# A change to a kernel

A Trainium2 kernel in raw Bass. Each change is traced through the code before it is run; then its result is given, and at the end why.

## The inputs

From the reference program:

~~~python
D_MODEL = 1024
BATCH = 1
SEQ = 512
DEPTH = 2
N_EVEN = (DEPTH + 1) // 2
N_ODD = DEPTH // 2
EPS = 1e-6
S5_WIDTH = D_MODEL // 2
S5_GROUP = 16
S5_GROUPS = S5_WIDTH // S5_GROUP
S5_STATE = 64
HG_WIDTH = D_MODEL - S5_WIDTH
HG_HEAD_DIM = 128
HG_HEADS = HG_WIDTH // HG_HEAD_DIM
HG_CHUNK = 32
EVEN_IN = S5_WIDTH + 4 * HG_WIDTH
HEAD_DIM = 64
N_Q_HEADS = D_MODEL // HEAD_DIM
N_KV_HEADS = max(1, N_Q_HEADS // 8)
GQA_GROUP = N_Q_HEADS // N_KV_HEADS
Q_WIDTH = N_Q_HEADS * HEAD_DIM
KV_WIDTH = N_KV_HEADS * HEAD_DIM
WINDOW = 128
ATT_BLOCK = 128
N_GROUPS = 4
EXPERTS_PER_GROUP = 4
N_EXPERTS = N_GROUPS * EXPERTS_PER_GROUP
TOP_K = 2
D_EXPERT = D_MODEL // 4
kernel_name = "hybrid_s5_hgrn2_swa_hmoe"
~~~

The reference program's inputs, by name, type and shape:

~~~text
x: float32 [1, 512, 1024]
even_mix_norm: float32 [1, 1024]
even_in_proj: float32 [1, 1024, 2560]
s5_lambda_re: float32 [1, 32, 64]
s5_lambda_im: float32 [1, 32, 64]
s5_log_step: float32 [1, 32]
s5_b_re: float32 [1, 32, 64, 16]
s5_b_im: float32 [1, 32, 64, 16]
s5_c_re: float32 [1, 32, 16, 64]
s5_c_im: float32 [1, 32, 16, 64]
s5_d: float32 [1, 512]
s5_glu_w: float32 [1, 512, 512]
hgrn_lower_bounds: float32 [3, 512]
hgrn_o_norm: float32 [1, 128]
even_out_proj: float32 [1, 1024, 1024]
odd_mix_norm: float32 [1, 1024]
odd_wqkv: float32 [1, 1024, 1280]
odd_q_norm: float32 [1, 64]
odd_k_norm: float32 [1, 64]
odd_sinks: float32 [1, 16]
odd_out_proj: float32 [1, 1024, 1024]
moe_norm: float32 [2, 1024]
moe_router_group: float32 [2, 1024, 4]
moe_router_group_bias: float32 [2, 4]
moe_router_expert: float32 [2, 1024, 16]
moe_router_expert_bias: float32 [2, 16]
moe_w_gate: float32 [2, 16, 1024, 256]
moe_w_up: float32 [2, 16, 1024, 256]
moe_w_down: float32 [2, 16, 256, 1024]
~~~

## The kernel

This version passes the check below. Parts that the changes do not touch are left out, as marked.

~~~python
import math
import concourse.bass as bass
from concourse import mybir
from contextlib import ExitStack
P = 128
SEQ, D = 512, 1024
TT, KD = SEQ // P, D // P
PAIRS = 16
STEP = 4
NSTEP = SEQ // STEP
HEADS, CH = 4, 32
NCHUNK = SEQ // CH
NQ, HD, WIN = 16, 64, 128
QW = NQ * HD
NG, EPG = 4, 4
NE = NG * EPG
# ... lines 17 to 29 left out
OVER_TILES = NE * (OVER // P)
EPS = 1e-6
def columns(widths):
    at, out = 0, {}
    for name, w in widths:
        out[name] = (at, at + w)
# ... lines 36 to 42 stand in the diff
                          ("router0", KD * 20), ("router1", KD * 20), ("bias0", 20), ("bias1", 20),
                          ("b_re", PAIRS * 32), ("b_im", PAIRS * 32), ("o_gain", 128), ("q_gain", HD),
                          ("k_gain", HD), ("sinks", NQ)])
FIRST_PARAM = PARAM["router0"][0]
# ... lines 47 to 54 left out
def trunk(nc, x_d, stream_d, cread_d, const_d, param_d, gains_d, out_d):
# ... lines 56 to 58 left out
    with ctx:
        def sb(name, n, dt=f32):
            return ctx.enter_context(nc.sbuf_tensor(name, [P, n], dt))
        def sem(name):
            return ctx.enter_context(nc.semaphore(name))
        def cut(t, at, *dims):
            n = math.prod(dims)
            v = t[:, at:at + n]
            if len(dims) == 2:
                v = v.rearrange("p (a b) -> p a b", b=dims[1])
            if len(dims) == 3:
                v = v.rearrange("p (a b c) -> p a b c", b=dims[1], c=dims[2])
            if len(dims) == 4:
                v = v.rearrange("p (a b c d) -> p a b c d", b=dims[1], c=dims[2], d=dims[3])
            return v
        ring = sb("ring", RING * SLOT)
        x_t = sb("x", TT * D)
        const, param = sb("const", N_CONST), sb("param", N_PARAM)
        small = sb("small", 1064)
        rows32, over32 = sb("rows32", NE, i32), sb("over32", 2 * OVER_TILES, i32)
        row_now, flag32 = sb("row_now", 1, i32), sb("flag32", 2, i32)
        with ExitStack() as plain:
            xs_t, hT_t, arena = [plain.enter_context(nc.sbuf_tensor(name, [P, n], f32))
                                 for name, n in (("xs", TT * D), ("hT", KD * SEQ), ("arena", 23552))]
        f32r = mybir.dt.float32r
        left_hi, left_lo = cut(sb("left_hi", KD * SEQ, f32r), 0, KD, 512), cut(sb("left_lo", KD * SEQ, f32r), 0, KD, 512)
        sb("kept0", 2048)
        w_hi1, w_lo1 = sb("w_hi1", SLOT, f32r), sb("w_lo1", SLOT, f32r)
# ... lines 87 to 92 stand in the diff
        low_flat = left_lo.rearrange("p k n -> p (k n)")
        hid_hi, hid_lo = [cut(low_flat, 2560 + 256 * i, 2, 128) for i in range(2)]
        PS = ctx.enter_context(nc.psum_tensor("PS", [P, 8, 512], f32))
        def con(name):
            return const[:, CONST[name][0]:CONST[name][1]]
        def par(name):
            return param[:, PARAM[name][0]:PARAM[name][1]]
        x, xs, hT = cut(x_t, 0, TT, D), cut(xs_t, 0, TT, D), cut(hT_t, 0, KD, SEQ)
        ident = con("ident")
        rows_d = nc.dram_tensor("rows", [SEQ, D], f32)
        sums_d = nc.dram_tensor("sums", [SEQ, D], f32)
        uT = cut(arena, 0, 4, 512)
        taps = cut(arena, 2048, 4, STEP, 128)
        in_re, in_im = cut(arena, 7168, STEP - 1, 512), cut(arena, 8704, STEP - 1, 512)
        in_b = arena[:, 4096:4608], arena[:, 6656:7168]
        in_tmp, read_tmp = arena[:, 4608:6144], arena[:, 20480:22528]
        inT = cut(arena, 11264, STEP, 2, 4, 128)
        read_re, read_nim = cut(arena, 15360, STEP + 1, 512), cut(arena, 17920, STEP + 1, 512)
        fT, qT0 = cut(arena, 7168, HEADS, 512), cut(arena, 9216, HEADS, 512)
        v_tm, g_tm = cut(arena, 11264, TT, 512), cut(arena, 13312, TT, 512)
        catT = cut(arena, 15360, KD, 512)
        cosT, nsinT = xs_t[:, 0:2048], xs_t[:, 2048:4096]
        parts = [[arena[:, 20480 + 512 * i:20992 + 512 * i] for i in range(4)],
                 [arena[:, 4608 + 512 * i:5120 + 512 * i] for i in range(4)]]
        xs5 = [(arena[:, 22528:23040], arena[:, 23040:23552]), (arena[:, 4096:4608], arena[:, 6656:7168])]
        keep_k = cut(arena, 4608, HEADS, 512)
        qe1, ke2, ke3 = cut(hT_t, 0, HEADS, 512), cut(hT_t, 2048, HEADS, 512), cut(xs_t, 0, HEADS, 512)
        q_masked = [arena[:, 2048:4608], arena[:, 17408:19968]]
        scores = [cut(arena, 19968 + 512 * i, 4, 128) for i in range(2)]
        ke3_tm = [cut(arena, 20992 + 512 * i, 4, 128) for i in range(2)]
        sq0 = arena[:, 21504:21504 + 2048]
        state = [cut(arena, 0, 15, 128), cut(xs_t, 2048, 15, 128)]
        o_all = qe1
        decay = cut(small, 1000, HEADS, NCHUNK)
        sq1 = arena[:, 0:QW]
        kn, vpad = cut(arena, 1280, TT, 128), cut(arena, 1792, 5, 2, 128)
        qT1, kT1 = cut(arena, 3072, 8, 512), arena[:, 7168:7168 + 640]
        probs = [cut(arena, 7808 + 2048 * i, 8, 256) for i in range(2)]
        probsT = [cut(arena, 11904 + 2048 * i, 4, 512) for i in range(2)]
        qn = cut(xs_t, 0, TT, QW)
        xrow = [arena[:, 1024 * i:1024 * (i + 1)] for i in range(2)]
        xT, hidT = cut(arena, 2048, KD, 128), cut(arena, 4608, 2, 128)
        yrow = [hT_t[:, 1024 * i:1024 * (i + 1)] for i in range(2)]
        gate_s, hid = hT_t[:, 2048:2304], hT_t[:, 2304:2560]
# ... lines 137 to 149 stand in the diff
        picks, taken = ro(2, TT, 16), ro(TT, 16)
        assert at_route[0] <= 22528, at_route[0]
        at = [0]
        def sm(*dims):
            v = cut(small, at[0], *dims)
# ... lines 155 to 157 left out
        ssq, std, rstd = sm(TT), sm(TT), sm(TT)
# ... lines 159 to 165 left out
        w_pair, w_rows, over_weights = sm(2, TT), sm(NE), sm(OVER_TILES)
# ... lines 167 to 175 left out
        const_in, param_in, cread_in = sem("const_in"), sem("param_in"), sem("cread_in")
        const_rest, param_rest = sem("const_rest"), sem("param_rest")
        x_in = [sem(f"x_in{i}") for i in range(TT)]
        slot_full = [sem(f"slot_full{i}") for i in range(RING)]
        slot_free = sem("slot_free")
        consts_set = sem("consts_set")
        std_done, rstd_done, xs_done = sem("std_done"), sem("rstd_done"), sem("xs_done")
        turned_psum, hT_done = sem("turned_psum"), sem("hT_done")
        turns_done, trig_done, coefs_done, bT_psum, bT_done = (sem("turns_done"), sem("trig_done"), sem("coefs_done"),
                                                               sem("bT_psum"), sem("bT_done"))
        lbsub = sem("lbsub")
# ... lines 187 to 189 left out
        u_psum, u_done, proj_psum, proj_done = sem("u_psum"), sem("u_done"), sem("proj_psum"), sem("proj_done")
        taps_psum, taps_done = sem("taps_psum"), sem("taps_done")
        bu_done, prod_done, state_done = sem("bu_done"), sem("prod_done"), sem("state_done")
        y_used, y_sum, gelu_done, glu_psum, glu_sig, a_done = (sem("y_used"), sem("y_sum"), sem("gelu_done"),
                                                               sem("glu_psum"), sem("glu_sig"), sem("a_done"))
        hg_act, hg_dve, hg_sub, hg_zero = sem("hg_act"), sem("hg_dve"), sem("hg_sub"), sem("hg_zero")
        keep_done, sum_done = sem("keep_done"), sem("sum_done")
        sc_psum, sc_done, ktr_psum, ktm_done, inc_psum, st_done, qm_done, o_psum, o_out = [
            sem(n) for n in ("sc_psum", "sc_done", "ktr_psum", "ktm_done", "inc_psum", "st_done", "qm_done", "o_psum", "o_out")]
        osq_done, ostd_done, on_done, otr_psum = [
            sem(n) for n in ("osq_done", "ostd_done", "on_done", "otr_psum")]
        mix_psum, mix_done = sem("mix_psum"), sem("mix_done")
        left_hi_done, left_lo_done = sem("left_hi_done"), sem("left_lo_done")
        w_hi_done, w_lo_done, w_used = sem("w_hi_done"), sem("w_lo_done"), sem("w_used")
        at_zero, qkv_psum, sqa_done, qstd_s, qkn_done, ss_a = [
            sem(n) for n in ("at_zero", "qkv_psum", "sqa_done", "qstd_s", "qkn_done", "ss_a")]
        qtr_psum, qT_done = sem("qtr_psum"), sem("qT_done")
        s_psum, s_biased, m_done, p_exp, p_norm, p_norm_odd, pt_psum, pt_done, att_psum, att_done = [
            sem(n) for n in ("s_psum", "s_biased", "m_done", "p_exp", "p_norm", "p_norm_odd", "pt_psum", "pt_done", "att_psum", "att_done")]
        tok_psum, tok_even, tok_odd = sem("tok_psum"), sem("tok_even"), sem("tok_odd")
        logit_psum, logit_read, gaps_done, exps_done, mask_done, rank_psum, hot_done, list_psum, route_done = [
            sem(n) for n in ("logit_psum", "logit_read", "gaps_done", "exps_done", "mask_done", "rank_psum", "hot_done", "list_psum",
                             "route_done")]
        flags_done, flag_psum, flag_set = sem("flags_done"), sem("flag_psum"), sem("flag_set")
        rows_in, got_row = sem("rows_in"), [sem(f"got_row{i}") for i in range(2)]
        xT_psum, xT_hi_done, xT_done, silu_done, hid_done, hidT_psum, hidT_hi_done, hidT_done, yrow_done = [
# ... lines 216 to 222 stand in the diff
                for layer in range(2)]
        block = ctx.enter_context(nc.Block())
        def slot(i):
# ... lines 226 to 246 left out
        def _(sp):
            for tt in range(TT):
                sp.dma_start(x[:, tt, :], x_d[tt * P:(tt + 1) * P, :]).then_inc(x_in[tt], 16)
# ... lines 250 to 262 left out
        def _(pool):
            nc.gpsimd.memset(eps_t, EPS).then_inc(consts_set, 1)
            nc.gpsimd.memset(half_pi, math.pi / 2).then_inc(consts_set, 1)
            def exact_exp(out, z, k, r, t):
# ... lines 267 to 271 left out
                ts(k, k, MAGIC, None, ALU.subtract)
# ... lines 273 to 302 left out
            nc.gpsimd.tensor_scalar(t0, t0, MAGIC, None, ALU.subtract)
            pool.drain()
            nc.gpsimd.tensor_tensor(turn, t3, t0, ALU.subtract).then_inc(turns_done, 1)
# ... lines 306 to 313 left out
            nc.gpsimd.tensor_scalar(t0, t0, MAGIC, None, ALU.subtract)
            pool.drain()
            nc.gpsimd.tensor_tensor(t3, t3, t0, ALU.subtract)
# ... lines 317 to 319 left out
            nc.gpsimd.tensor_scalar(turn_hi, t0, MAGIC12, None, ALU.subtract)
            pool.drain()
            nc.gpsimd.tensor_tensor(turn_lo, t3, turn_hi, ALU.subtract)
# ... lines 323 to 325 left out
            at_step = con("time")[:, 0:NSTEP].unsqueeze(1).to_broadcast([P, PAIRS, NSTEP])
            nc.gpsimd.tensor_tensor(cosT.rearrange("p (i c) -> p i c", c=NSTEP), at_step,
                                    turn_hi.unsqueeze(2).to_broadcast([P, PAIRS, NSTEP]), ALU.mult).then_inc(turns_done, 1)
            f4 = fT.rearrange("p h (c j) -> p h c j", j=CH)
            def differences(h):
                pool.wait_ge(sum_done, h + 1)
                shape = [P, NCHUNK, CH]
                nc.gpsimd.tensor_tensor(ke2[:, h, :].rearrange("p (c j) -> p c j", j=CH), f4[:, h, :, :],
                                        f4[:, h, :, CH // 2 - 1:CH // 2].to_broadcast(shape), ALU.subtract).then_inc(hg_sub, 1)
                nc.gpsimd.tensor_tensor(ke3[:, h, :].rearrange("p (c j) -> p c j", j=CH),
                                        f4[:, h, :, CH - 1:CH].to_broadcast(shape), f4[:, h, :, :], ALU.subtract)\
                    .then_inc(hg_sub, 1)
            pool.wait_ge(y_used, 4)
            nc.gpsimd.memset(arena[:, 19968:20992], 0.0).then_inc(hg_zero, 1)
# ... lines 340 to 346 left out
            differences(3)
            pool.wait_ge(proj_done, 16)
            nc.gpsimd.tensor_tensor(cut(arena, 13312, 16, 128), cut(arena, 13312, 16, 128),
                                    par("o_gain").unsqueeze(1).to_broadcast([P, 16, 128]), ALU.mult).then_inc(hg_zero, 1)
# ... lines 351 to 363 stand in the diff
                return pool.indirect_dma_start(xrow[j], None, rows_d[:, :], bass.IndirectOffsetOnAxis(index, 0),
                                               bounds_check=SEQ - 1, oob_is_err=False)
            def store(layer, j, index):
                return pool.indirect_dma_start((sums_d, out_d)[layer][:, :], bass.IndirectOffsetOnAxis(index, 0), yrow[j], None,
# ... lines 368 to 387 left out
            def experts_over(layer):
# ... lines 389 to 409 left out
                    with pool.Fori(1, NE - 1) as e:
                        expert(e, e * 3 + (s0 - 1), e * 3 + (s0 + 4))
                    expert(NE - 1, s0 + 3 * NE - 4, s0 + 3 * NE - 1)
# ... lines 413 to 419 stand in the diff
            nc.gpsimd.tensor_tensor(w_lo[0], slot(OUT1), w_hi[0], ALU.subtract).then_inc(w_lo_done, 1)
            for u in range(8):
                pool.wait_ge(m_done, 2 * (u + 1))
                pr = probs[u % 2].rearrange("p (j v) k -> p j v k", v=2)[:, :, 0, :]
                inverse = asum[u % 2].rearrange("p (j v) -> p j v", v=2)[:, :, 0:1].to_broadcast([P, 4, 256])
# ... lines 425 to 430 left out
        def _(act):
# ... lines 432 to 441 left out
            def deviation(occ, tt, squares):
                act.activation(squares[:, tt, :], x[:, tt, :], ACT.Square, accum_out=ssq[:, tt:tt + 1])
                act.drain()
                act.activation(std[:, tt:tt + 1], ssq[:, tt:tt + 1], ACT.Sqrt, bias=eps_t, scale=1.0 / D).then_inc(std_done, 1)
# ... lines 446 to 455 stand in the diff
                        act.activation(xs[:, tt - 1, :], x[:, tt - 1, :], ACT.Copy, scale=rstd[:, tt - 1:tt]).then_inc(xs_done, 1)
            def expert_hi(layer, m, it=0):
                i, pair = EXP0[layer] + m, (m + 2) % 3
# ... lines 459 to 466 left out
            def token_turns(layer):
                act.dma_start(gain_row, gains_d[layer, :, :]).then_inc(param_rest, 16)
# ... lines 469 to 471 left out
                for tt in range(TT + 1):
                    if tt < TT:
                        act.wait_ge(mix_done, 8 * layer + TT + tt + 1)
                        deviation(2 * layer + 1, tt, rows)
# ... lines 476 to 484 left out
            act.dma_start(param[:, FIRST_PARAM:], param_d[:, FIRST_PARAM:]).then_inc(param_rest, 16)
# ... lines 486 to 622 left out
                        act.activation(yrow[0], PS[:, 4:6, :].rearrange("p a b -> p (a b)"), ACT.Copy).then_inc(s["yrow"], 1)
                    act.wait_ge(s["stored"], 16 * OVER_TILES)
                if_over(act, layer, body)
            def load_sums():
# ... lines 627 to 633 stand in the diff
            load_sums()
            norm(2)
            act.wait_ge(at_zero, 1)
            for tt in range(TT):
# ... lines 638 to 642 left out
                act.activation(arena[:, 1024:1152], PS[:, b + 2, 0:128], ACT.Square).then_inc(sqa_done, 1)
# ... lines 644 to 677 left out
        def _(dve):
            V = nc.vector
            def tt_(out, a, b, op):
                return V.tensor_tensor(out, a, b, op)
            def ts(out, a, s1, op0, s2=None, op1=None):
                return V.tensor_scalar(out, a, s1, s2, op0, op1) if op1 is not None else V.tensor_scalar(out, a, s1, None, op0)
            def stt(out, a, s, b, op0, op1):
                return V.scalar_tensor_tensor(out, a, s, b, op0, op1)
            def inverse(occ, tt):
                dve.wait_ge(std_done, TT * occ + tt + 1)
                V.reciprocal(rstd[:, tt:tt + 1], std[:, tt:tt + 1]).then_inc(rstd_done, 1)
            def scaled(mixer, tt):
                for b in range(2):
                    dve.wait_ge(turned_psum, 2 * (TT * mixer + tt) + b + 1)
                    tt_(hT[:, 4 * b:4 * b + 4, tt * 128:tt * 128 + 128], PS[:, b, :].rearrange("p (a b) -> p a b", b=128),
                        par(f"gain{2 * mixer}")[:, 4 * b:4 * b + 4].unsqueeze(2).to_broadcast([P, 4, 128]), ALU.mult)\
# ... lines 694 to 700 left out
            def weights_lo(layer, s):
                dve.wait_ge(w_hi_done, HELD * layer + s + 1)
                tt_(w_lo[s % 2], slot((OUT0, OUT1)[layer] + s), w_hi[s % 2], ALU.subtract).then_inc(w_lo_done, 1)
# ... lines 704 to 710 left out
            V.reciprocal(inv_den, t4)
            def expert_lo(layer, m, it=0):
                i, pair = EXP0[layer] + m, (m + 2) % 3
                dve.wait_ge(w_hi_done, it * 6 + held(layer, m))
                tt_(w_lo[pair], slot(i), w_hi[pair], ALU.subtract).then_inc(w_lo_done, 1)
# ... lines 716 to 720 left out
            tt_(lbexp, raw, lbmax.unsqueeze(1).to_broadcast([P, 3, HEADS]), ALU.subtract).then_inc(lbsub, 1)
# ... lines 722 to 727 left out
            ts(t4, pw_re[:, 0, :], 1.0, ALU.subtract)
# ... lines 729 to 736 left out
            tt_(z_im, z_im, m1, ALU.subtract)
# ... lines 738 to 741 left out
            dve.wait_ge(param_rest, 16)
            br = par("b_re").rearrange("p (a b) -> p a b", b=32)
            bi = par("b_im").rearrange("p (a b) -> p a b", b=32)
            zr32 = z_re.unsqueeze(2).to_broadcast([P, PAIRS, 32])
            zi32 = z_im.unsqueeze(2).to_broadcast([P, PAIRS, 32])
# ... lines 747 to 753 left out
            tt_(b_re, b_re, tmp[0], ALU.subtract)
            tt_(b_im, b_im, tmp[1], ALU.add)
            def power(n, k, count):
# ... lines 757 to 759 left out
                ar, ai = (v.unsqueeze(1).to_broadcast([P, count, PAIRS]) for v in (ar, ai))
# ... lines 761 to 765 left out
                tt_(pw_re[:, to, :], m[0], m[1], ALU.subtract)
# ... lines 767 to 770 left out
            def grown(base, re, im, tmp, count, op_re, op_im):
                shape = [P, count, PAIRS, 32]
                a_re, a_im = (v[:, 0:count, :].unsqueeze(3).to_broadcast(shape) for v in (pw_re, pw_im))
                out_re, out_im = (v.rearrange("p k (a b) -> p k a b", b=32) for v in (re, im))
                in0_re, in0_im = (v.rearrange("p (a b) -> p a b", b=32).unsqueeze(1).to_broadcast(shape) for v in base)
# ... lines 776 to 785 left out
            grown(in_b, in_re, in_im, in_tmp, STEP - 1, ALU.subtract, ALU.add).then_inc(coefs_done, 1)
# ... lines 787 to 799 left out
            stt(cosT, nsinT, MAGIC, cosT, ALU.subtract, ALU.subtract).then_inc(coefs_done, 1)
# ... lines 801 to 803 left out
            grown((read_re[:, 0, :], read_nim[:, 0, :]), read_re[:, 1:, :], read_nim[:, 1:, :], read_tmp, STEP, ALU.add, ALU.subtract).then_inc(coefs_done, 1)
# ... lines 805 to 817 left out
            def expand_taps():
                dve.wait_ge(taps_psum, 1)
                for b in range(4):
                    ins = tt_(taps[:, b, :, :].rearrange("p k (q h) -> p k q h", h=32),
                              PS[:, 4, 128 * b:128 * b + 128].rearrange("p (k h) -> p k h", h=32).unsqueeze(2)
                              .to_broadcast([P, STEP, 4, 32]),
                              con("pair_diag").unsqueeze(1).unsqueeze(3).to_broadcast([P, STEP, 4, 32]), ALU.mult)
                ins.then_inc(taps_done, 1)
            def products_in(b):
                c, ns, q = cosT[:, 512 * b:512 * b + 512], nsinT[:, 512 * b:512 * b + 512], parts[b % 2]
# ... lines 828 to 837 left out
                tt_(q[0], q[0], q[1], ALU.subtract)
                tt_(q[2], q[2], q[3], ALU.add)
                dve.drain()
            def scan_and_products(b):
                c, ns, q = cosT[:, 512 * b:512 * b + 512], nsinT[:, 512 * b:512 * b + 512], parts[b % 2]
                re, im = xs5[b % 2]
                for j in range(4):
                    m = mag_step[:, 4 * b + j:4 * b + j + 1].to_broadcast([P, NSTEP])
                    for z in (q[0], q[2]):
                        V.tensor_tensor_scan(z[:, 128 * j:128 * j + 128], m, z[:, 128 * j:128 * j + 128], 0.0, ALU.mult, ALU.add)
# ... lines 848 to 856 left out
                tt_(im, im, q[3], ALU.subtract).then_inc(state_done, 1)
            def skip(b):
                dve.wait_ge(y_used, b + 1)
                stt(uT[:, b, :], uT[:, b, :], par("d_skip")[:, b:b + 1], PS[:, 4 + b % 2, :], ALU.mult, ALU.add)\
# ... lines 861 to 867 left out
            def summed_logs(h):
                dve.wait_ge(hg_act, 2)
                V.tensor_tensor_scan(fT[:, h, :], con("chunk_reset"), fT[:, h, :], 0.0, ALU.mult, ALU.add).then_inc(sum_done, 1)
# ... lines 871 to 905 left out
            def causal(h):
                dve.wait_ge(sc_psum, h + 1)
                for blk in range(4):
                    ins = V.copy_predicated(scores[h % 2][:, blk, :], con("chunk_causal").bitcast(i32),
                                            PS[:, h % 2, blk * 128:blk * 128 + 128])
                ins.then_inc(sc_done, 1)
            def states(h):
# ... lines 913 to 918 left out
                V.tensor_copy(st[:, 0, :], PS[:, 3, 0:128])
                for c in range(1, NCHUNK - 1):
                    dve.drain()
                    ins = stt(st[:, c, :], st[:, c - 1, :], decay[:, h, c:c + 1],
# ... lines 923 to 936 left out
            V.reduce_sum(ossq, sq0.rearrange("p (a b) -> p a b", b=128), AX.X).then_inc(osq_done, 1)
            dve.wait_ge(ostd_done, 1)
            V.reciprocal(ostd, ostd)
            dve.drain()
            o16 = cut(hT_t, 0, 16, 128)
            tt_(o16, o16, ostd.unsqueeze(2).to_broadcast([P, 16, 128]), ALU.mult)
# ... lines 943 to 953 left out
            for b in range(4):
                dve.wait_ge(left_hi_done, b + 1)
                tt_(left_lo[:, 4 + b, :], catT[:, b, :], left_hi[:, b, :], ALU.subtract).then_inc(left_lo_done, 1)
            for h in range(HEADS):
                dve.wait_ge(left_hi_done, 4 + h + 1)
                tt_(left_lo[:, h, :], PS[:, 2 + h % 2, :], left_hi[:, 4 + h, :], ALU.subtract).then_inc(left_lo_done, 1)
            weights_lo(0, 1)
            def residual(layer):
                def second_half(tt):
# ... lines 963 to 966 left out
                    V.tensor_copy(tokT[tt % 2][:, 4:8, :], PS[:, 1, :].rearrange("p (a b) -> p a b", b=128)).then_inc(tok_odd, 1)
                def logits(tt):
                    dve.wait_ge(logit_psum, TT * layer + tt + 1)
# ... lines 970 to 975 stand in the diff
                    tt_(xv, xv, PS[:, 4 + tt, :], ALU.add).then_inc(mix_done, 1)
                weights_lo(layer, 2)
                for tt in range(TT):
                    add(0, tt)
                weights_lo(layer, 3)
                expert_lo(layer, 0)
                for tt in range(TT + 2):
                    if tt < TT:
                        add(1, tt)
# ... lines 985 to 990 stand in the diff
                listed = PS[:, 3, 128:128 + NE]
                ts(absent, listed, 0.5, ALU.is_lt, 2.0e6, ALU.mult)
                dve.drain()
                return stt(into, absent, -1.0, listed, ALU.add, ALU.add)
            def hot_ranks():
                return tt_(rank_hot, con("time")[:, 0:128].unsqueeze(1).to_broadcast([P, 2 * TT, 128]),
                           ranks.unsqueeze(2).to_broadcast([P, 2 * TT, 128]), ALU.is_equal)
            def route(layer):
                def first_max(values, n, most, place, scratch, hot):
                    iota = con("iota4").unsqueeze(1).to_broadcast([P, n, 4])
                    V.reduce_max(most, values, AX.X)
                    dve.drain()
                    tt_(scratch, values, most.unsqueeze(2).to_broadcast([P, n, 4]), ALU.is_lt)
                    dve.drain()
                    stt(scratch, scratch, 64.0, iota, ALU.mult, ALU.add)
                    dve.drain()
                    V.tensor_reduce(place, scratch, AX.X, ALU.min)
                    dve.drain()
                    tt_(hot, iota, place.unsqueeze(2).to_broadcast([P, n, 4]), ALU.is_equal)
# ... lines 1010 to 1016 left out
                stt(tiles4(rest), tiles5(first_hot)[:, :, 1:5, :], -3.0e38, tiles5(logit)[:, :, 1:5, :], ALU.mult, ALU.add)
                group_hot = tiles5(first_hot)[:, :, 0, :]
                group16 = group_hot.unsqueeze(3).to_broadcast([P, TT, 4, 4])
                tt_(picks[:, 0, :, :].rearrange("p t (g e) -> p t g e", e=4), tiles5(first_hot)[:, :, 1:5, :], group16, ALU.mult)
                dve.drain()
                first_max(rest, TT * 4, top2, top2_at, below2, second_hot)
                tt_(picks[:, 1, :, :].rearrange("p t (g e) -> p t g e", e=4), tiles4(second_hot), group16, ALU.mult)
                dve.drain()
# ... lines 1025 to 1031 stand in the diff
                tt_(picked_rank.rearrange("p (a t) e -> p a t e", a=2), picks,
                    PS[:, 3, 0:64].rearrange("p (t e) -> p t e", e=16).unsqueeze(1).to_broadcast([P, 2, TT, 16]), ALU.mult)
                dve.drain()
                V.reduce_sum(ranks, picked_rank, AX.X)
                dve.drain()
                hot_ranks().then_inc(hot_done, 1)
                tt_(gap4, gap4, group_hot, ALU.mult)
                ts(beyond, ranks, float(CAP), ALU.is_ge)
# ... lines 1040 to 1046 stand in the diff
                V.reduce_sum(gate_sum, group_exp, AX.X)
                ts(pair_sum, gap, 1.0, ALU.add)
                dve.drain()
                tt_(gate_sum, gate_sum, pair_sum, ALU.mult)
                dve.drain()
                V.reciprocal(w_pair[:, 0, :], gate_sum)
# ... lines 1053 to 1061 stand in the diff
                V.tensor_copy(flag32[:, 0:1], PS[:, 2, 0:1]).then_inc(flag_set, 1)
            def experts(layer):
                base = layer * NE
                def row_los(j, n):
                    dve.wait_ge(xT_hi_done, n + 1)
                    tt_(row_lo[j], PS[:, 0:2, :].rearrange("p a (b c) -> p (a b) c", c=128), row_hi[j], ALU.subtract)\
                        .then_inc(xT_done, 1)
                def gated(n, e):
                    dve.wait_ge(silu_done, n + 1)
                    stt(hid, gate_s, w_rows[:, bass.ds(e, 1)], PS[:, 2, FE:2 * FE], ALU.mult, ALU.mult).then_inc(hid_done, 1)
                def hidden_los(n):
                    dve.wait_ge(hidT_hi_done, n + 1)
                    tt_(hid_lo, PS[:, 3, 0:256].rearrange("p (a b) -> p a b", b=128), hid_hi, ALU.subtract).then_inc(hidT_done, 1)
                def step(e, it=0):
                    hidden_los(it * 2 + (base + e))
                    expert_lo(layer, down_slot(e), it)
                    expert_lo(layer, gate_slot(e + 2), it)
                    gated(it * 2 + (base + e + 1), it * 2 + (e + 1))
# ... lines 1080 to 1085 stand in the diff
                step(0)
                step(1)
                with dve.Fori(0, NE // 2 - 2) as it:
                    for j in range(2):
                        step(2 + j, it)
                hidden_los(base + NE - 2)
                expert_lo(layer, down_slot(NE - 2))
                expert_lo(layer, down_slot(NE - 1))
                gated(base + NE - 1, NE - 1)
                hidden_los(base + NE - 1)
            def experts_over(layer):
                def body(s):
                    for r in range(OVER // P):
                        ts(ranks, ranks, float(P), ALU.subtract)
# ... lines 1100 to 1102 left out
                        V.tensor_copy(over_weights.rearrange("p (e r) -> p e r", r=OVER // P)[:, :, r], PS[:, 3, 144:144 + NE])
# ... lines 1104 to 1108 left out
                    with dve.Fori(0, OVER_TILES) as q:
                        dve.wait_ge(s["xT_psum"], q + 1)
                        V.tensor_copy(xT, PS[:, 0:2, :].rearrange("p a (b c) -> p (a b) c", c=128)).then_inc(s["xT"], 1)
                        dve.wait_ge(s["silu"], q + 1)
                        stt(hid, gate_s, over_weights[:, bass.ds(q, 1)], PS[:, 2, FE:2 * FE], ALU.mult, ALU.mult).then_inc(s["hid"], 1)
                        dve.wait_ge(s["hidT_psum"], q + 1)
                        V.tensor_copy(hidT, PS[:, 3, 0:256].rearrange("p (a b) -> p a b", b=128)).then_inc(s["hidT"], 1)
# ... lines 1116 to 1126 left out
            for tt in range(TT):
                if tt in (1, 2):
                    heads_out(tt - 1, (0, 1, 0), V.tensor_copy, dve)
                b = 2 + 3 * (tt % 2)
                dve.wait_ge(sqa_done, tt + 1)
                V.reduce_sum(qss, arena[:, 0:1152].rearrange("p (a b) -> p a b", b=HD), AX.X).then_inc(ss_a, 1)
                dve.wait_ge(qstd_s, tt + 1)
                V.reciprocal(qstd, qstd)
                dve.drain()
                qv = qn[:, tt, :].rearrange("p (a b) -> p a b", b=HD)
                tt_(qv, PS[:, b:b + 2, :].rearrange("p a (c d) -> p (a c) d", d=HD),
                    qstd[:, 0:16].unsqueeze(2).to_broadcast([P, 16, HD]), ALU.mult)
                kv = kn[:, tt, :].rearrange("p (a b) -> p a b", b=HD)
                tt_(kv, PS[:, b + 2, 0:128].rearrange("p (c d) -> p c d", d=HD),
                    qstd[:, 16:18].unsqueeze(2).to_broadcast([P, 2, HD]), ALU.mult)
                dve.drain()
                tt_(qv, qv, kq_gain.unsqueeze(1).to_broadcast([P, 16, HD]), ALU.mult)
                tt_(kv, kv, par("k_gain").unsqueeze(1).to_broadcast([P, 2, HD]), ALU.mult).then_inc(qkn_done, 1)
            def biased(u):
# ... lines 1146 to 1149 left out
                table = con("dist_first") if n == 0 else con("dist")
                for t in range(2):
                    dve.wait_ge(s_psum, 2 * u + t + 1)
                    for j in (2 * t, 2 * t + 1):
                        for kv in range(2):
                            head = 8 * kv + 4 * jq + j
                            ins = stt(pr[:, 2 * j + kv, :], table, con("slope")[:, head:head + 1],
# ... lines 1157 to 1161 left out
                V.reduce_max(m, pr, AX.X)
# ... lines 1163 to 1166 left out
                tt_(ane[u % 2].rearrange("p (j v) -> p j v", v=2), sink, m2, ALU.subtract)
                dve.drain()
                ts(m, m, -1.0, ALU.mult).then_inc(m_done, 1)
            def summed(u):
# ... lines 1171 to 1173 left out
                V.reciprocal(asum[u % 2], asum[u % 2]).then_inc(m_done, 1)
            def attended(u):
                n, jq = u // 2, u % 2
                dve.wait_ge(att_done, u + 1)
                tt_(left_lo[:, 4 * jq:4 * jq + 4, n * 128:n * 128 + 128], PS[:, 4, :].rearrange("p (a b) -> p a b", b=128),
                    left_hi[:, 4 * jq:4 * jq + 4, n * 128:n * 128 + 128], ALU.subtract).then_inc(left_lo_done, 1)
# ... lines 1180 to 1191 left out
        def _(pe):
            mm = nc.tensor.matmul
# ... lines 1194 to 1219 left out
            for cb in range(4):
                if cb >= 2:
                    pe.wait_ge(u_done, cb - 1)
                for k in range(KD):
                    ins = mm(PS[:, 2 + cb % 2, :], k512(k // 4)[:, k % 4, cb * 128:cb * 128 + 128], hT[:, k, :],
# ... lines 1225 to 1322 left out
            def head_scores(h):
# ... lines 1324 to 1326 left out
                for blk in range(4):
                    m = slice(blk * 128, blk * 128 + 128)
                    ins = mm(PS[:, h % 2, m], ke2[:, h, m], qe1[:, h, m], start=True, stop=True)
# ... lines 1330 to 1337 left out
            def head_increments(h):
# ... lines 1339 to 1344 left out
                for c in range(NCHUNK - 1):
                    r = slice(32 * (c % 4), 32 * (c % 4) + 32)
                    ins = mm(PS[:, 3 + c % 4, (c // 4) * 128:(c // 4) * 128 + 128], ke3_tm[h % 2][r, c // 4, :],
                             v_tm[r, c // 4, h * 128:h * 128 + 128], start=True, stop=True, tile_position=(32 * (c % 4), 0))
                ins.then_inc(inc_psum, 1)
            def head_out(h):
# ... lines 1351 to 1355 left out
                for blk in range(4):
                    out = PS[:, 7, blk * 128:blk * 128 + 128]
                    mm(out, scores[h % 2][:, blk, :], v_tm[:, blk, h * 128:h * 128 + 128], start=True, stop=False)
                    for r in range(4):
                        if 4 * blk + r == 0:
                            continue
                        ins = mm(out, q_masked[h % 2][:, 640 * blk + 128 * r:640 * blk + 128 * r + 128],
# ... lines 1363 to 1375 left out
            for b in range(4):
                for k in range(4):
                    ins = mm(PS[:, (0, 1, 4, 5)[b], :], k512(GLU0)[:, k, b * 128:b * 128 + 128], catT[:, k, :], start=k == 0, stop=k == 3)
# ... lines 1379 to 1392 left out
            def out_proj(layer, lo_place, lefts):
# ... lines 1394 to 1405 left out
                def logits(tt):
# ... lines 1407 to 1411 left out
                    for k in range(KD):
                        ins = mm(PS[:, 2 + tt % 2, 0:20], tokT[tt % 2][:, k, :], w[:, k, :], start=k == 0, stop=k == KD - 1)
                    ins.then_inc(logit_psum, 1)
                def products(s, tt):
                    m = slice(tt * 128, tt * 128 + 128)
                    for q in range(4):
# ... lines 1418 to 1420 left out
                        for n, (a, b) in enumerate(((hi, w[0]), (hi, w[1]), (lo, w[0]))):
                            ins = mm(PS[:, 4 + tt, :], a, b, start=k == 0 and n == 0, stop=k == KD - 1 and n == 2)
# ... lines 1423 to 1442 left out
            def route(layer):
                pe.wait_ge(mask_done, layer + 1)
                mm(PS[:, 3, 0:64], con("before"), taken.rearrange("p t e -> p (t e)"), start=True, stop=False)
                for t in range(TT - 1):
                    ins = mm(PS[:, 3, 16 * (t + 1):64].rearrange("p (t e) -> p t e", e=16), con("ones"),
                             taken[:, t:t + 1, :].to_broadcast([P, TT - 1 - t, 16]), start=False, stop=t == TT - 2)
                ins.then_inc(rank_psum, 1)
                pe.wait_ge(hot_done, layer + 1)
                lists(128, row_values).then_inc(list_psum, 1)
                pe.wait_ge(flags_done, layer + 1)
                mm(PS[:, 2, 0:1], con("ones"), flag_f, start=True, stop=True).then_inc(flag_psum, 1)
                pe.wait_ge(weighed, layer + 1)
# ... lines 1455 to 1463 stand in the diff
                def row_turns(j, n, got):
                    pe.wait_ge(got_row[j], got)
                    if not isinstance(n, int) or n >= 1:
# ... lines 1467 to 1470 left out
                def gate_up(half, e, it=0):
# ... lines 1472 to 1479 left out
                    for q in range(4):
# ... lines 1481 to 1483 left out
                        for t, (a, b) in enumerate(((hi, w[0]), (hi, w[1]), (lo, w[0]))):
                            ins = mm(PS[:, 2, :], a, b, start=k == 0 and t == 0, stop=k == KD - 1 and t == 2)
# ... lines 1486 to 1493 left out
                def down(e, it=0):
# ... lines 1495 to 1501 left out
                    for half in range(2):
                        for k in range(2):
                            at = k * D + half * 512
                            w = [v[pair][:, at:at + 512] for v in (w_hi, w_lo)]
                            for t, (a, b) in enumerate(((hid_hi[:, k, :], w[0]), (hid_hi[:, k, :], w[1]), (hid_lo[:, k, :], w[0]))):
                                ins = mm(PS[:, 4 + half, :], a, b, start=k == 0 and t == 0, stop=k == 1 and t == 2)
# ... lines 1508 to 1527 left out
            def experts_over(layer):
                def body(s):
                    for r in range(OVER // P):
                        pe.wait_ge(s["hot"], r + 1)
                        lists(128, row_values)
                        lists(144, weight_values).then_inc(s["list_psum"], 1)
                    with pe.Fori(0, NE) as e:
                        for r in range(OVER // P):
# ... lines 1536 to 1543 left out
                            for k in range(KD):
                                ins = mm(PS[:, 2, :], xT[:, k, :], over_w[:, 512 * k:512 * k + 512], start=k == 0, stop=k == KD - 1)
# ... lines 1546 to 1551 left out
                            for half in range(2):
                                for k in range(2):
                                    at = 2 * SLOT + k * D + half * 512
                                    ins = mm(PS[:, 4 + half, :], hidT[:, k, :], over_w[:, at:at + 512], start=k == 0, stop=k == 1)
# ... lines 1556 to 1562 left out
            def project(tt):
# ... lines 1564 to 1567 left out
                for part in range(3):
                    n = 512 if part < 2 else 256
                    for k in range(KD):
# ... lines 1571 to 1574 left out
                        ins = mm(PS[:, b + part, 0:n], hT[:, k, tt * 128:tt * 128 + 128], w, start=k == 0, stop=k == KD - 1)
# ... lines 1576 to 1592 left out
            def att_scores(u):
                n, jq = u // 2, u % 2
                for t in range(2):
                    if u >= 1:
                        pe.wait_ge(s_biased, 2 * u + t - 1)
                    for j in (2 * t, 2 * t + 1):
                        for kv in range(2):
                            d = slice(64 * kv, 64 * kv + 64)
                            ins = mm(PS[:, 2 * t + kv, (j % 2) * 256:(j % 2) * 256 + 256],
# ... lines 1602 to 1621 left out
            for u in range(8):
# ... lines 1623 to 1635 left out
                for b in range(4):
                    pe.wait_ge(pt_done, 4 * u + b + 1)
                    ins = mm(PS[:, 4, :], vpad[:, n + b % 2, b // 2, :], probsT[u % 2][:, b, :], start=b == 0, stop=b == 3)
# ... lines 1639 to 1643 left out
def laid_out(i):
    import numpy as np
    f = {k: np.asarray(v) for k, v in i.items()}
    def rows(w, k):
        return w.reshape(k, P, -1).transpose(1, 0, 2)
    stream = np.zeros((N_SLOTS, P, SLOT), np.float32)
# ... lines 1650 to 1654 left out
    for s, c in enumerate((0, 2, 1, 3, 4)):
        put(2 * s, rows(w_in[:, 512 * c:512 * (c + 1)], KD))
    put(GLU0, rows(f["s5_glu_w"][0], 4))
    def halves(w):
        return rows(w, KD).reshape(P, KD, 2, 512).transpose(0, 2, 1, 3)
# ... lines 1660 to 1662 left out
    put(QKV0, rows(q[:, :512], KD))
    put(QKV0 + 2, rows(q[:, 512:], KD))
    put(QKV0 + 4, rows(qkv[:, QW:], KD))
    put(OUT1, halves(f["odd_out_proj"][0].reshape(2, 8, HD, D).transpose(1, 0, 2, 3).reshape(QW, D)))
    for layer in range(2):
        for e in range(NE):
            at, own = EXP0[layer], e % NG * EPG + e // NG
            gu = np.concatenate([f["moe_w_gate"][layer, own], f["moe_w_up"][layer, own]], 1)
            put(at + gate_slot(e), rows(gu, KD))
            put(at + down_slot(e), rows(f["moe_w_down"][layer, own], 2))
    param = np.zeros((P, N_PARAM), np.float32)
# ... lines 1674 to 1678 left out
    for layer in range(2):
        w = np.concatenate([f["moe_router_group"][layer], f["moe_router_expert"][layer]], 1)
        setp(f"router{layer}", rows(w, KD))
        setp(f"bias{layer}", np.concatenate([f["moe_router_group_bias"][layer], f["moe_router_expert_bias"][layer]]))
    setp("lam_re", f["s5_lambda_re"][0].reshape(PAIRS, P).T)
    setp("lam_im", f["s5_lambda_im"][0].reshape(PAIRS, P).T)
    setp("log_step", np.repeat(f["s5_log_step"][0].reshape(PAIRS, 2), 64, axis=1).T)
    for name in ("b_re", "b_im"):
        b = f["s5_" + name][0].reshape(PAIRS, 2, 64, 16)
        v = np.zeros((2, 64, PAIRS, 2, 16), np.float32)
# ... lines 1689 to 1697 left out
    cread = np.zeros((2, 64, 2, PAIRS, 2, 16), np.float32)
# ... lines 1699 to 1704 left out
    const = np.zeros((P, N_CONST), np.float32)
    def setc(name, v):
        a, b = CONST[name]
        const[:, a:b] = v
    p, c = np.arange(P)[:, None], np.arange(512)[None, :]
    setc("ident", np.eye(P))
    setc("time", c)
    far = np.float32(1.0e30)
    dist = p - c[:, :256] + P
    inside = (dist >= 0) & (dist < WIN)
    setc("dist", np.where(inside, dist, far))
    setc("dist_first", np.where(inside & (c[:, :256] >= P), dist, far))
    setc("chunk_causal", (p // CH == c[:, :P] // CH) & (p <= c[:, :P]))
    setc("chunk_reset", c % CH != 0)
    setc("before", p < c[:, :P])
# ... lines 1720 to 1726 stand in the diff
    return {"x_in": f["x"][0], "stream": stream, "cread": cread, "const_in": const, "param_in": param, "gains": gains}
def kernel(**inputs):
    import numpy as np
# ... lines 1730 to 1733 left out
    for name, a in laid_out(inputs).items():
        arrays[name] = np.ascontiguousarray(a)
# ... lines 1736 to 1740 left out
~~~

## The check

Each version is built for the chip and then run in the instruction-level simulator with its race detector on. The run must end, and the outputs must be finite and agree with the reference within bounds. A version can fail by a data race, a semaphore race, a deadlock, NaN or inf, wrong values, a read of memory that it has not written, or a refusal by the build. The simulator fills memory that was never written with NaN and refuses most reads of bytes that still belong to an earlier tile.

## Change 1, to the kernel above

~~~diff
--- before.py
+++ after.py
@@ -36,7 +36,7 @@
         at += w
     return out, at
 CONST, N_CONST = columns([("ident", 128), ("time", 512), ("dist_first", 256), ("dist", 256), ("chunk_causal", 128),
-                          ("chunk_reset", 512), ("before", 128), ("ones", 128), ("iota4", 4), ("row_of", 2 * TT),
+                          ("chunk_reset", 512), ("before", 128), ("ones", 128), ("iota4", 4), ("row_of", 4 * TT),
                           ("slope", NQ), ("pair_diag", 4)])
 PARAM, N_PARAM = columns([("gain0", KD), ("gain1", KD), ("gain2", KD), ("gain3", KD), ("lam_re", PAIRS),
                           ("lam_im", PAIRS), ("log_step", PAIRS), ("d_skip", 4), ("bounds", 3 * HEADS),
@@ -87,6 +87,12 @@
         sb("kept1", 13312 - 2048 - 2 * SLOT)
         w_hi2, w_lo2 = sb("w_hi2", SLOT, f32r), sb("w_lo2", SLOT, f32r)
         w_hi0, w_lo0 = sb("w_hi0", SLOT, f32r), sb("w_lo0", SLOT, f32r)
+        sb("kept2", 22528 - 21504)
+        bf16 = mybir.dt.bfloat16
+        rank_hot = cut(sb("rank_hot", 2 * TT * P, bf16), 0, 2 * TT, P)
+        row_values, weight_values = [sb(name, n * 2 * TT * NE, bf16)[:, :].rearrange("p (k n e) -> p k n e", n=2 * TT, e=NE)
+                                     for name, n in (("row_values", 2), ("weight_values", 3))]
+        w_split = sb("w_split", 3 * 2 * TT, bf16)
         w_hi, w_lo = [w_hi0[:, :], w_hi1[:, :], w_hi2[:, :]], [w_lo0[:, :], w_lo1[:, :], w_lo2[:, :]]
         left_flat = left_hi.rearrange("p k n -> p (k n)")
         row_hi, row_lo = [[cut(left_flat, 1024 * (2 * i + j), KD, 128) for j in range(2)] for i in range(2)]
@@ -137,13 +143,11 @@
         over_w = arena[:, 15104:15104 + 3 * SLOT]
         tokT = [cut(arena, 11264 + 1024 * i, KD, 128) for i in range(2)]
         rows, gain_row = cut(arena, 6144, TT, D), arena[:, 10240:11264]
-        rank_hot = cut(arena, 22528, 2 * TT, 128)
         at_route = [21504]
         def ro(*dims):
             v = cut(arena, at_route[0], *dims)
             at_route[0] += math.prod(dims)
             return v
-        row_values, weight_values = ro(2 * TT, 16), ro(2 * TT, 16)
         logit, below, first_hot = ro(TT * 5, 4), ro(TT * 5, 4), ro(TT * 5, 4)
         top, top_at, top2, top2_at = ro(TT * 5), ro(TT * 5), ro(TT * 4), ro(TT * 4)
         rest, below2, second_hot = ro(TT * 4, 4), ro(TT * 4, 4), ro(TT * 4, 4)
@@ -216,7 +220,7 @@
             sem(n) for n in ("xT_psum", "xT_hi_done", "xT_done", "silu_done", "hid_done", "hidT_psum", "hidT_hi_done",
                              "hidT_done", "yrow_done")]
         sums_in, weighed, weights_psum = sem("sums_in"), sem("weighed"), sem("weights_psum")
-        x_back = [sem(f"x_back{i}") for i in range(TT)]
+        rows_made = sem("rows_made")
         stored = [sem(f"stored{i}") for i in range(2)]
         over = [{n: sem(f"over_{n}{layer}") for n in ("hot", "list_psum", "listed", "weights", "row", "xT_psum", "xT", "gate_up",
                                                       "silu", "hid", "hidT_psum", "hidT", "y_psum", "yrow", "stored")}
@@ -351,13 +355,8 @@
             def send_rows(layer):
                 pool.wait_ge(mix_psum, 8 * layer + 1)
                 nc.gpsimd.memset(arena[:, 0:2048], 0.0)
-                pool.wait_ge(param_rest, 16 * (layer + 2))
                 for tt in range(TT):
-                    pool.wait_ge(rstd_done, TT * (2 * layer + 1) + tt + 1)
-                    nc.gpsimd.tensor_scalar(rows[:, tt, :], x[:, tt, :], rstd[:, tt:tt + 1], None, ALU.mult)
-                    pool.drain()
-                    nc.gpsimd.tensor_tensor(rows[:, tt, :], rows[:, tt, :], gain_row, ALU.mult)
-                    pool.drain()
+                    pool.wait_ge(rows_made, TT * layer + tt + 1)
                     pool.dma_start(rows_d[tt * P:(tt + 1) * P, :], rows[:, tt, :]).then_inc(rows_in, 16)
                     pool.dma_start((sums_d, out_d)[layer][tt * P:(tt + 1) * P, :], x[:, tt, :]).then_inc(sums_in, 16)
             def fetch(j, index):
@@ -413,7 +412,7 @@
                 if_over(pool, layer, body)
             experts(0)
             experts_over(0)
-            pool.wait_ge(x_back[TT - 1], 16)
+            pool.wait_ge(x_in[TT - 1], 32)
             nc.gpsimd.memset(kT1[:, 0:128], 0.0)
             nc.gpsimd.memset(vpad, 0.0).then_inc(at_zero, 1)
             pool.wait_ge(w_hi_done, HELD + 1)
@@ -446,10 +445,7 @@
             def norm(occ):
                 for tt in range(TT + 1):
                     if tt < TT:
-                        if occ == 0:
-                            act.wait_ge(x_in[tt], 16)
-                        else:
-                            act.wait_ge(x_back[tt], 16)
+                        act.wait_ge(x_in[tt], 32 if occ else 16)
                         deviation(occ, tt, xs)
                     if tt >= 1:
                         act.wait_ge(rstd_done, TT * occ + tt)
@@ -627,7 +623,7 @@
                 for j in range(2):
                     act.wait_ge(stored[j], 16 * (NE // 2))
                 for tt in range(TT):
-                    act.dma_start(x[:, tt, :], sums_d[P * tt:P * (tt + 1), :]).then_inc(x_back[tt], 16)
+                    act.dma_start(x[:, tt, :], sums_d[P * tt:P * (tt + 1), :]).then_inc(x_in[tt], 16)
             token_turns(0)
             experts(0)
             experts_over(0)
@@ -970,6 +966,10 @@
                     stt(logit[:, 5 * tt:5 * tt + 5, :], PS[:, 2 + tt % 2, 0:20].rearrange("p (a b) -> p a b", b=4),
                         rstd[:, tt:tt + 1], par(f"bias{layer}").rearrange("p (a b) -> p a b", b=4), ALU.mult, ALU.add)\
                         .then_inc(logit_read, 1)
+                def token_rows(tt):
+                    if tt == 0:
+                        dve.wait_ge(param_rest, 16 * (layer + 2))
+                    stt(rows[:, tt, :], x[:, tt, :], rstd[:, tt:tt + 1], gain_row, ALU.mult, ALU.mult).then_inc(rows_made, 1)
                 def add(half, tt):
                     dve.wait_ge(mix_psum, 8 * layer + TT * half + tt + 1)
                     xv = x[:, tt, half * 512:half * 512 + 512]
@@ -985,6 +985,7 @@
                         inverse(2 * layer + 1, tt)
                     if 1 <= tt <= TT:
                         second_half(tt - 1)
+                        token_rows(tt - 1)
                     if tt >= 2:
                         logits(tt - 2)
             def list_rows(into):
@@ -1025,7 +1026,8 @@
                 tt_(taken, picks[:, 0, :, :], picks[:, 1, :, :], ALU.add).then_inc(mask_done, 1)
                 top5 = top.rearrange("p (t g) -> p t g", g=5)
                 picks8 = picks.rearrange("p a t e -> p (a t) e")
-                tt_(row_values, picks8, con("row_of").unsqueeze(2).to_broadcast([P, 2 * TT, 16]), ALU.mult)
+                tt_(row_values, picks8.unsqueeze(1).to_broadcast([P, 2, 2 * TT, 16]),
+                    con("row_of").rearrange("p (k n) -> p k n", k=2).unsqueeze(3).to_broadcast([P, 2, 2 * TT, 16]), ALU.mult)
                 tt_(group_exp, tiles5(logit)[:, :, 0, :], top5[:, :, 0:1].to_broadcast([P, TT, 4]), ALU.subtract)
                 tt_(gap4, top2.rearrange("p (t g) -> p t g", g=4), top5[:, :, 1:5], ALU.subtract)
                 dve.wait_ge(rank_psum, layer + 1)
@@ -1040,7 +1042,6 @@
                 dve.drain()
                 V.reduce_sum(gap, gap4, AX.X).then_inc(gaps_done, 1)
                 V.reduce_sum(flag_f, beyond, AX.X).then_inc(flags_done, 1)
-                expert_lo(layer, 1)
                 dve.wait_ge(list_psum, layer + 1)
                 list_rows(rows32[:, :]).then_inc(route_done, 1)
                 dve.wait_ge(exps_done, layer + 1)
@@ -1053,9 +1054,18 @@
                 dve.drain()
                 tt_(w_pair[:, 1, :], w_pair[:, 0, :], gap, ALU.mult)
                 dve.drain()
-                tt_(weight_values, picks8, w_pair.rearrange("p a t -> p (a t)").unsqueeze(2).to_broadcast([P, 2 * TT, 16]),
+                left = w_pair.rearrange("p a t -> p (a t)")
+                parts = [w_split[:, 2 * TT * k:2 * TT * (k + 1)] for k in range(3)]
+                for k in range(3):
+                    V.tensor_copy(parts[k], left)
+                    dve.drain()
+                    if k < 2:
+                        tt_(left, left, parts[k], ALU.subtract)
+                        dve.drain()
+                tt_(weight_values, picks8.unsqueeze(1).to_broadcast([P, 3, 2 * TT, 16]),
+                    w_split[:, :].rearrange("p (k n) -> p k n", k=3).unsqueeze(3).to_broadcast([P, 3, 2 * TT, 16]),
                     ALU.mult).then_inc(weighed, 1)
-                expert_lo(layer, 2)
+                expert_lo(layer, 1)
                 dve.wait_ge(weights_psum, layer + 1)
                 V.tensor_copy(w_rows, PS[:, 3, 144:144 + NE])
                 dve.wait_ge(flag_psum, layer + 1)
@@ -1080,6 +1090,7 @@
                     row_los(e % 2, it * 2 + (base + e + 2))
                     expert_lo(layer, gate_slot(e + 2) + 1, it)
                 row_los(0, base)
+                expert_lo(layer, 2)
                 row_los(1, base + 1)
                 gated(base, 0)
                 expert_lo(layer, 3)
@@ -1455,9 +1466,11 @@
                 lists(144, weight_values).then_inc(weights_psum, 1)
             def lists(at, values):
                 out = PS[:, 3, at:at + NE].rearrange("p (e g) -> p e g", g=NG)
+                parts = 2 if values is row_values else 3
                 for n in range(2 * TT):
-                    ins = mm(out, rank_hot[:, n, :], values[:, n, :].rearrange("p (g e) -> p e g", e=EPG),
-                             start=n == 0, stop=n == 2 * TT - 1)
+                    for k in range(parts):
+                        ins = mm(out, rank_hot[:, n, :], values[:, k, n, :].rearrange("p (g e) -> p e g", e=EPG),
+                                 start=n == 0 and k == 0, stop=n == 2 * TT - 1 and k == parts - 1)
                 return ins
             def experts(layer):
                 base = layer * NE
@@ -1720,7 +1733,7 @@
     setc("ones", 1.0)
     setc("iota4", c[:, :4])
     n = c[:, :2 * TT]
-    setc("row_of", P * (n % TT) + p + 1)
+    setc("row_of", np.concatenate([P * (n % TT) + 0 * p, p + 1 + 0 * n], 1))
     setc("pair_diag", p // 32 == c[:, :4])
     setc("slope", -(2.0 ** (-8.0 * np.arange(1, NQ + 1) / NQ))[None, :])
     gains = np.stack([np.broadcast_to(f["moe_norm"][layer], (P, D)) for layer in range(2)])
~~~

### Trace

1. The hunks, in the diff's order.
- `row_of` widens from 8 to 16 columns, and `slope` and `pair_diag` move by 8.
- New overlays follow `w_lo0`: `kept2`, then bf16 `rank_hot`, `row_values`, `weight_values` and `w_split`. The arena forms of the first three go.
- `x_back[4]` is removed, `rows_made` is added, and `x_in[tt]` now counts to 32.
- `send_rows` on Pool loses its `rstd_done` and `param_rest` waits, two tensor ops and two drains per tile. It waits on `rows_made`.
- Pool and ACT wait for `x_in` at 32, and `load_sums` increments `x_in`.
- DVE gains `token_rows`. `route` builds values in 2 and 3 parts, and `expert_lo(1)` and `expert_lo(2)` move later.
- `lists` on PE runs 16 or 24 bf16 matmuls into bank 3.
- The `row_of` data becomes two halves.

2. Where do the overlays land? A gate/up matrix is 8 × 512 = 4096 words in two slots, so SLOT is 2048. `xs` and `hT` lie under `left_hi` and `left_lo`. Arena words run: `kept0` 0–2048, pair 1 to 6144, `kept1` to 13312, pairs 2 and 0 to 21504, `kept2` to 22528. Then `rank_hot` takes 512 words (to 23040), `row_values` 128 (to 23168), `weight_values` 192 (to 23360) and `w_split` 12 (to 23372). The arena ended at 23552, so the stack's peak there is unchanged.

3. Does the const growth overflow SBUF? It adds 32 bytes. Known bytes: `xs`, `hT` and `arena` 126976, `x` 16384, `const` 2088 × 4 = 8352, `param` near 1752 × 4 = 7008, `small` 4256. That is 162976. `RING` is in a left-out line. Six slots would add 49152, giving 212128, and the int32 tensors about 460 more if there are 48 over tiles. A kernel can use about 212,800 bytes, so about 200 bytes remain even then. The printed lines show no overflow.

4. Does anything live at 22528–23552 clash? `xs5[0]` and `sq0` belong to the layer 0 mixers. DVE itself reads `sq0` before its own increment of `osq_done`, long before `route`. `over_w` ends at 15104 + 6144 = 21248, and `probsT` at 16000. The `ro` region is asserted to end by 22528. The values survive to `experts_over`, because the expert pairs stop at 21504.

5. Is bf16 exact here? The first half of `row_of` holds 0, 128, 256 and 384; the second holds 1 to 128. All need at most 8 significant bits. `rank_hot` and the picks are 0 or 1. For n = 5 and p = 127 the parts are 128 and 128, which sum in fp32 to 256, as the old P·1 + 127 + 1 did. Weights use three rounded parts with exact residuals, about 24 bits. Each copy and each subtract is followed by `dve.drain()`. The values are right.

6. Are shapes and names legal? `[P, 2, 8, 16]` and `[P, 3, 8, 16]` have three free dims, like the `[P, STEP, 4, 32]` operands. `concatenate` of two (128, 8) arrays fits 16 columns. `values is row_values` compares one Python object, so the count is 2, and 3 for weights. `parts` inside `route` is local and leaves the S5 `parts` alone. Both matmul operands are bf16 in SBUF and the sum is fp32 in PSUM.

7. Does the longer group disturb bank 3? `start` holds only at n = 0, k = 0, and `stop` at n = 7, k = parts − 1. The Trainium skill's PSUM page says a first matmul clears the written bits of the whole bank but no data. Ranks at 0:64 are read before `hot_done`, and DVE reads 128:144 before it raises `weighed`. No second group is open, so no partial sum is lost.

8. `token_rows`: is its data ready? ACT's Square writes `rows[:, tt, :]`, drains, then raises `std_done`. `inverse(2 * layer + 1, tt)` waits for that, and the `stt` comes one trip later, so scratch and result are ordered. `x[tt]` is final because that `std_done` itself follows `mix_done`. `gain_row` is covered by `param_rest` at 32 in layer 0 and 48 in layer 1.

9. `rstd` is a per-partition scalar, and the Vector page warns that a directly following op reads such a value stale. For tile 0, `add(1, 1)` raises `mix_done`, ACT answers with `std_done`, and `inverse` waits for it before `token_rows(0)`. For tile 3, `second_half(2)`, `token_rows(2)`, `logits(1)` and `second_half(3)` stand between. The page says one intervening op removes the staleness. The PE wait that would also order it is left out.

10. `x_in`: can a wait be met by the wrong increment? SP brings each to 16. ACT waits for 16 in `norm(0)` before its own later `load_sums` adds 16. The waits at 32 need both transfers, and ACT's is issued only after `stored`. Only the ordered pair reaches 32.

11. Moved low parts: can they deadlock? `expert_lo` waits on `w_hi_done` only, and its order 0, 1, 2, 3 is kept, so `w_lo_done` values keep their meaning. Gate slots 0 and 1 serve expert 0, while part 2 belongs to the next gate. `row_los(0, base)` needs the transposed row and its high part, neither of which needs low part 2. `gated(base, 0)` needs parts 0 and 1, both issued. No cycle shows.

12. The removed drains: Pool's `memset(arena[:, 0:2048], 0.0)` writes both `xrow` buffers and has no increment. Formerly the loop's `pool.drain()` finished it before `fetch` issued an indirect DMA into the same bytes. `rows_made` comes from DVE and orders nothing about the memset. What remains are `rows_in`, whose DMAs may not prove the memset complete, and whatever stands before the first `fetch`. Those lines (368 to 387) are left out, so a drain there is neither shown nor excluded. In time, the memset sits behind `mix_psum` 8·layer + 1, while the fetch needs the whole projection, routing and `route_done`. Values are safe, and only the formal order is open.

13. Do the Pool stores read finished data? `rows_made` ≥ 4·layer + tt + 1 comes on completion of the `stt` that wrote `rows[tt]` and read the final `x[tt]`. Both DMAs wait for it.

14. Weighing: numbers, space, shapes, counts and PSUM groups close. The riskiest access is the indirect write into `xrow` after an undrained memset, a possible data race whose deciding lines are absent. The riskiest new read is `rows[tt]` by the Pool DMA, closed by `pool.wait_ge(rows_made, TT * layer + tt + 1)`. The forecast is a pass, with a data race as the main alternative.

Verdict before the run: it passes the check (chance of passing: 64 in 100).

### Result

The version failed with a data race.

~~~text
RaceCondition: Single-core race (core 0)
WRITE(arena) without proper synchronization with prior op WRITE(arena) which is Pool instruction #84, but this WRITE is only synchronized with Pool instructions through #83. The current op is SDMA packets on SWDGE queue 0 (qPoolDynamic) engines 0,1,2,3,4,5,6,7,8,9,10,11,12,13,14,15 (#8 on engine 0).
Prior Instruction I-440 :  PL Memset wait:S[mix_psum]>=1 out=[dt.float32@arena_set:[[23552, 128], [1, 2048]]] mode=Const constant=0 
Current Instruction I-457 :  PL DMACopy out=[dt.float32@arena_set:[[23552, 128], [1, 1024]]] in=[dt.float32@rows_set:[[1024, 512], [1, 1024]], dt.int32@rows32_set:[[16, 128], [1, 1]], R[Pool_val_511_455]] queue=qPoolDynamic mode=Copy oob_is_err=False cce_op=AluOpType.bypass single_packet=False ant_dge_precooked=False  update:S[got_row0]+=16
~~~

## Trying a fix

Step 12 found this fault. Pool instruction #84 is the `memset(arena[:, 0:2048], 0.0)` in `send_rows`, and the current write is the indirect DMA into `xrow[0]`, which raises `got_row0`. Pool is synchronized only through #83, so a `pool.drain()` must follow the memset.

~~~diff
--- before.py
+++ after.py
@@ -356,4 +356,5 @@
                 pool.wait_ge(mix_psum, 8 * layer + 1)
                 nc.gpsimd.memset(arena[:, 0:2048], 0.0)
+                pool.drain()
                 for tt in range(TT):
                     pool.wait_ge(rows_made, TT * layer + tt + 1)
~~~

The drain completes the memset before Pool issues any later DMA, which is what the removed loop drains did, so both `xrow` buffers are covered in both layers. It adds no semaphore count, no space and no wait on another engine. The remaining risk is a second fault that the first one hid, such as the reuse of `x_in`, the moved `expert_lo(layer, 2)` or the `rstd` scalar read in `token_rows`. Chance of passing: 80 in 100.

The patched version passed the check.

The run confirms that the drain orders the memset before the fetch; the patched version was not run on a chip. The patch cures the fault and keeps all of the change. It gives up the overlap of the memset with Pool's wait and the first stores. The cause's "must follow the memset" is too strong: an increment on the memset with a Pool wait before the first fetch would also supply the order.

## Why change 1 failed

A DMA that Pool issues later in program order is not thereby ordered after an earlier Pool compute write. The Trainium skill's GPSIMD page says that an instruction's completion gates only what waits on its semaphore, and its PSUM page says that a drain waits until the engine is fully idle. Before the change, the first trip's `pool.drain()` in the tile loop protected these lines.

On a chip a late zero would erase a fetched row. But projection and routing likely separate the two by far more than one memset. Harm is unclear; not run.

The trace in hindsight. The forecast was wrong. Step 12 found the exact pair and saw that the removed drains had ordered it. It then settled the matter by time: "Values are safe, and only the formal order is open." The check has a race detector that asks for order, and elapsed time supplies none. Step 12 also left `rows_in` as something that "may not prove the memset complete". The message settles that: the memset is #84, and at the fetch Pool was synchronized only through #83.

Step 14 therefore should have ranked the data race above a pass. The message shows that no line left out of the print supplied the order: at the fetch, Pool was synchronized only through #83. The waits and orders that steps 10, 11 and 13 argued for drew no complaint in that run.

To carry over. When a change removes compute work and its drains from a Pool sequence, list every earlier Pool write that those drains also completed, and find an order for it, such as a drain, or a wait on a semaphore that the write raises, before a DMA touches the same bytes; a long interval in time is not such an order.
